# A change to a kernel

A Trainium2 kernel in Tile. Each change is traced through the code before it is run; then its result is given, and at the end why.

## The inputs

From the reference program:

~~~python
D_MODEL = 1024
BATCH = 1
SEQ = 1024
DEPTH = 1
CHUNK = 64
Q_BLOCK = 128
PLE_DIM = 256
FOX_HEADS = 8
FOX_HEAD_DIM = 64
FOX_WIDTH = FOX_HEADS * FOX_HEAD_DIM
RWKV_HEADS = 8
RWKV_HEAD_DIM = 64
RWKV_WIDTH = RWKV_HEADS * RWKV_HEAD_DIM
DECAY_LORA = 64
AAA_LORA = 64
GATE_LORA = 128
VRES_LORA = 32
D_FF = 2816
CONV_WIDTH = 3
N_BRANCH = 2
FOX_COLS = 3 * FOX_WIDTH + FOX_HEADS
RWKV_COLS = 3 * RWKV_WIDTH + DECAY_LORA + AAA_LORA + GATE_LORA
GATE_COLS = N_BRANCH * D_MODEL
N_IN = FOX_COLS + RWKV_COLS + GATE_COLS
RMS_EPS = 1e-6
GN_EPS = 64e-5
NEG_BIG = -1e30
kernel_name = "hybrid_fox_rwkv7_convffn_ple"
_first_inputs = setup_inputs
~~~

The reference program's inputs, by name, type and shape:

~~~text
x: float32 [1, 1024, 1024]
p: float32 [1, 1, 1024, 256]
g_mix: float32 [1, 1024]
w_in: float32 [1, 1024, 5384]
b_f: float32 [1, 8]
g_qnorm: float32 [1, 64]
g_knorm: float32 [1, 64]
mu_shift: float32 [1, 1792]
w_decay_up: float32 [1, 64, 512]
w0: float32 [1, 512]
w_aaa_up: float32 [1, 64, 512]
a0: float32 [1, 512]
w_gate_up: float32 [1, 128, 512]
k_k: float32 [1, 512]
k_a: float32 [1, 512]
r_k: float32 [1, 8, 64]
gn_g: float32 [1, 512]
gn_b: float32 [1, 512]
w_vres_down: float32 [0, 1024, 32]
w_vres_up: float32 [0, 32, 512]
v0: float32 [0, 512]
w_o_fox: float32 [1, 512, 1024]
w_o_rwkv: float32 [1, 512, 1024]
w_out: float32 [1, 1024, 1024]
g_ffn: float32 [1, 1024]
w_up: float32 [1, 1024, 5632]
conv_w: float32 [1, 3, 5632]
conv_b: float32 [1, 5632]
w_down: float32 [1, 2816, 1024]
g_ple: float32 [1, 1024]
w_ple_gate: float32 [1, 1024, 1024]
w_ple_up: float32 [1, 256, 1024]
~~~

## The kernel

This version passes the check below. Parts that the changes do not touch are left out, as marked.

~~~python
import numpy as np
import concourse.bass as bass
import concourse.tile as tile
from concourse import mybir
F32 = mybir.dt.float32
F32R = mybir.dt.float32r
BF16 = mybir.dt.bfloat16
AF = mybir.ActivationFunctionType
ALU = mybir.AluOpType
AX = mybir.AxisListType
PSUM = bass.MemoryType.PSUM
P = 128
T = 1024
D = 1024
NTB = T // P
NKB = D // P
C = 64
NC = T // C
HP = 4
DFF = 2816
NFB = DFF // P
RMS_EPS = 1e-6
GN_EPS = 64e-5
NEG = -1e30
EM05 = float(np.float32(np.exp(-0.5)))
O_Q, O_K, O_V, O_F = 0, 512, 1024, 1536
O_R = 1544
O_G = 1544 + 1792
(PC_MU, PC_A0, PC_KK, PC_KA, PC_RK, PC_GNG, PC_GNB, PC_QN, PC_KN) = (0, 14, 18, 22, 26, 30, 34, 38, 39)
PC_CW = 40
NPAR = 40 + 176
(X_V, X_GE, X_RE, X_GO, X_RO, X_R, X_BE, X_BO) = range(8)
NX = 8
def flat(gens):
    for g in gens:
        yield from g
def run(gen):
    for _ in gen:
        pass
def interleave(*parts):
    live = [[g, n, 0.0] for g, n in parts]
    while live:
        it = min(live, key=lambda e: e[2] / e[1])
        try:
            it[2] += next(it[0]) or 0.0
        except StopIteration:
            live.remove(it)
def merge(*gens):
    live = list(gens)
    while live:
        for g in list(live):
            try:
                yield next(g)
            except StopIteration:
                live.remove(g)
class Net:
    def __init__(self, tc, a, out, dbg=None):
        self.tc, self.nc, self.a, self.out = tc, tc.nc, a, out
        self.dbg = dbg or {}
        self.live = []
        self.wq = tc.nc.sync
    def dump(self, name, sb, idx=None):
        if name in self.dbg:
            d = self.dbg[name]
            self.nc.sync.dma_start(d if idx is None else d[idx], sb)
    def pool(self, name, bufs=1, space=None, side=None):
# ... lines 67 to 71 left out
        cm = self.tc.tile_pool(**kw)
        p = cm.__enter__()
        self.live.append(cm)
        def close():
            self.live.remove(cm)
            cm.__exit__(None, None, None)
        return p, close
    def consts(self, tmp):
        nc, a = self.nc, self.a
        cp = self.cp
        self.ident = cp.tile([P, P], F32, name="ident")
# ... lines 83 to 85 left out
        self.triu = cp.tile([P, P], F32, name="triu")
# ... lines 87 to 89 left out
        self.ones = cp.tile([P, P], F32, name="ones")
        nc.gpsimd.memset(self.ones, 1.0)
        self.bones = cp.tile([P, P], F32, name="bones")
# ... lines 93 to 95 left out
        self.ind2 = cp.tile([P, 2], F32, name="ind2")
        nc.vector.tensor_copy(self.ind2, self.bones[:, 0:128:64])
        self.tri = cp.tile([P, P], F32, name="tri")
        nc.vector.tensor_mul(self.tri, self.triu, self.bones)
        nc.vector.tensor_scalar(self.tri, self.tri, -EM05, None, op0=ALU.mult)
        self.smask = cp.tile([P, P], F32, name="smask")
# ... lines 102 to 109 left out
        cm = tmp.tile([P, P], F32, name="cm")
# ... lines 111 to 113 left out
        self.cmask = cp.tile([P, P], BF16, name="cmask")
        nc.vector.tensor_copy(self.cmask, cm)
        self.identb = cp.tile([P, P], BF16, name="identb")
        nc.vector.tensor_copy(self.identb, self.ident)
        self.par = cp.tile([P, NPAR], F32, name="par")
        self.omu = cp.tile([P, 14], F32, name="omu")
        self.oka = cp.tile([P, 4], F32, name="oka")
        self.qn8 = cp.tile([P, 1], F32, name="qn8")
        self.junk1 = cp.tile([P, 1], F32, name="junk1")
        nc.scalar.activation(self.junk1, self.ones[:, 0:1], AF.Sqrt)
        self.pend = cp.tile([P, HP, NC], F32, name="pend")
    def params(self, part, pool, psum):
        nc, a = self.nc, self.a
        at, n = ((0, 40), (40, 88), (128, 88))[part]
        rows = pool.tile([n, P], F32, name=f"rows{part}", tag=f"rows{part}", bufs=1)
# ... lines 129 to 136 left out
        elif part == 1:
            dma(rows, a["conv_w"][0:2, :].rearrange("j (n p) -> (j n) p", p=P))
        else:
            dma(rows[0:44, :], a["conv_w"][2:3, :].rearrange("j (n p) -> (j n) p", p=P))
            dma(rows[44:88, :], a["conv_b"].rearrange("(n p) -> n p", p=P))
        pt = psum.tile([P, 512], F32, name="ps", tag="ps")
        nc.tensor.transpose(pt[:, 0:n], rows, self.ident[0:n, 0:n])
        nc.vector.tensor_copy(self.par[:, at:at + n], pt[:, 0:n])
        if part == 0:
            nc.vector.tensor_scalar(self.omu, self.par[:, PC_MU:PC_MU + 14], -1.0, 1.0, op0=ALU.mult, op1=ALU.add)
            nc.vector.tensor_scalar(self.oka, self.par[:, PC_KA:PC_KA + 4], -1.0, 1.0, op0=ALU.mult, op1=ALU.add)
            nc.vector.tensor_scalar(self.qn8, self.par[:, PC_QN:PC_QN + 1], 0.125, None, op0=ALU.mult)
    def pc(self, at, j=0):
        return self.par[:, at + j:at + j + 1]
    def split(self, raw, H, L, eng=None):
        eng = eng or self.nc.vector
        n = raw.shape[1]
        parts = [(H, L, raw)]
        if len(raw.shape) == 3 and n * raw.shape[2] > 1024:
            parts = [(H[:, i:i + n // 2], L[:, i:i + n // 2], raw[:, i:i + n // 2]) for i in (0, n // 2)]
        for h, l, r in parts:
            self.nc.scalar.copy(h, r)
            eng.tensor_sub(l, r, h.bitcast(F32))
    def wload(self, src, pool=None, tag="w", bufs=None, eng=None, rbufs=None):
        nc, pool = self.nc, pool or self.wp
        k, n = src.shape[0] // P, src.shape[1]
        kw = {} if bufs is None else dict(bufs=bufs)
        raw = pool.tile([P, k, n], F32, name=tag + "r", tag=tag + "r", **(dict(bufs=rbufs) if rbufs else kw))
        self.wq.dma_start(raw, src.rearrange("(k p) n -> p k n", p=P))
        H = pool.tile([P, k, n], F32R, name=tag + "h", tag=tag + "h", **kw)
        L = pool.tile([P, k, n], F32R, name=tag + "l", tag=tag + "l", **kw)
        self.split(raw, H[:], L[:], eng)
        return H, L
    def mm3(self, ps, pairs):
        nc = self.nc
        n = len(pairs)
        for i, ((lh, ll), (rh, rl)) in enumerate(pairs):
            nc.tensor.matmul(ps, lhsT=lh, rhs=rh, start=(i == 0), stop=False)
            nc.tensor.matmul(ps, lhsT=lh, rhs=rl, start=False, stop=False)
            nc.tensor.matmul(ps, lhsT=ll, rhs=rh, start=False, stop=(i == n - 1))
    def gemmT(self, o, W, h):
        nc = self.nc
        (H, L), (hh, hl) = W, h
        for k in range(NKB):
            nc.tensor.matmul(o, lhsT=H[:, k, :], rhs=hh[:, k, :], start=(k == 0), stop=False)
            nc.tensor.matmul(o, lhsT=H[:, k, :], rhs=hl[:, k, :], start=False, stop=False)
            nc.tensor.matmul(o, lhsT=L[:, k, :], rhs=hh[:, k, :], start=False, stop=(k == NKB - 1))
            yield 0.65
    def rsqrt(self, y, m, tmp):
        nc = self.nc
        nc.scalar.activation(tmp, m, AF.Sqrt)
        nc.vector.reciprocal(y, tmp)
        nc.vector.tensor_mul(tmp, y, y)
        nc.vector.tensor_mul(tmp, tmp, m)
        nc.vector.tensor_scalar(tmp, tmp, -0.5, 1.5, op0=ALU.mult, op1=ALU.add)
        nc.vector.tensor_mul(y, y, tmp)
    def gain(self, name, g=None):
        if g is None:
            g = self.wp.tile([P, D], F32, name="wr", tag="wr")
        self.nc.sync.dma_start(g, self.a[name].rearrange("(o n) -> o n", o=1).broadcast_to([P, D]))
        return g
    def rms_scale(self, src, xn, stp):
        nc = self.nc
        st = stp.tile([P, 4], F32, name="nst", tag="nst", bufs=4)
        nc.scalar.activation(xn, src, AF.Square, accum_out=st[:, 0:1])
        nc.vector.tensor_scalar(st[:, 1:2], st[:, 0:1], 1.0 / D, RMS_EPS, op0=ALU.mult, op1=ALU.add)
        self.rsqrt(st[:, 2:3], st[:, 1:2], st[:, 3:4])
        return st[:, 2:3]
    def rmsT(self, tb, src, g, hT, xn, scale, pool=False):
        nc = self.nc
        if pool:
            nc.gpsimd.tensor_mul(xn, src, g)
            nc.vector.tensor_scalar(xn, xn, scale, None, op0=ALU.mult)
        else:
            nc.vector.scalar_tensor_tensor(xn, src, scale, g, op0=ALU.mult, op1=ALU.mult)
        self.turn(tb, xn, hT)
    def turn(self, tb, xn, hT):
        nc = self.nc
        hh, hl = hT[tb // 4]
        ts = slice((tb % 4) * P, (tb % 4) * P + P)
        for k4 in range(0, NKB, 4):
            ps = self.ps.tile([P, 512], F32, name="ps", tag="ps")
            for k in range(4):
                nc.tensor.transpose(ps[:, k * P:k * P + P], xn[:, (k4 + k) * P:(k4 + k) * P + P], self.ident)
            p3 = ps[:].rearrange("p (k t) -> p k t", t=P)
            nc.scalar.copy(hh[:, k4:k4 + 4, ts], p3)
            nc.vector.tensor_sub(hl[:, k4:k4 + 4, ts], p3, hh[:, k4:k4 + 4, ts].bitcast(F32))
    def norm_rows(self, tb, g, xn, stp):
        x = self.x1[tb]
        self.nc.vector.scalar_tensor_tensor(xn, x, self.rms_scale(x, xn, stp), g, op0=ALU.mult, op1=ALU.mult)
        return xn
    def norm(self, tb, g, hT, xn, stp):
        self.turn(tb, self.norm_rows(tb, g, xn, stp), hT)
    def htile(self, pool, name):
        return tuple(pool.tile([P, NKB, 512], F32R, name=name + x, tag=name + x, bufs=1) for x in "hl")
    def shift(self, ps, mi, zs):
        nc = self.nc
        nc.scalar.activation(zs, ps, AF.Copy, scale=self.omu[:, mi:mi + 1])
        nc.vector.scalar_tensor_tensor(zs[:, 1:T], ps[:, 0:T - 1], self.pc(PC_MU, mi), zs[:, 1:T],
                                       op0=ALU.mult, op1=ALU.add)
    def shifted(self, col, mi, zs):
        W = self.wload(self.a["w_in"][:, col:col + P])
        ps = self.zt.tile([P, T], F32, name="zt", tag="zt")
        for half in range(2):
            yield from self.gemmT(ps[:, half * 512:half * 512 + 512], W, self.hT[half])
        self.shift(ps, mi, zs)
    def lora(self, i, ps):
        nc, p0 = self.nc, self.p0
        if i == 0:
            self.dwT = p0.tile([65, T], F32, name="dwT")
            self.zda = p0.tile([P, T], F32, name="zda")
            nc.vector.memset(self.dwT[64:65, :], 1.0)
            self.shift(ps, 12, self.zda)
            nc.scalar.activation(self.dwT[0:64, :], self.zda[0:64, :], AF.Tanh)
        else:
            self.sdg = p0.tile([P, T], F32, name="sdg")
            self.shift(ps, 13, self.sdg)
            nc.scalar.activation(self.sdg, self.sdg, AF.Sigmoid)
    def lora_w(self):
        nc, a, p0 = self.nc, self.a, self.p0
        self.wd = p0.tile([65, 512], F32, name="wd")
        self.wa = p0.tile([P, 512], F32, name="wa")
        self.wg = p0.tile([P, 512], F32, name="wg")
# ... lines 260 to 271 left out
        self.yRd = [dt([P, T], F32, name=f"yRd{h}") for h in range(HP)]
        self.pud = dt([NTB, P, T], F32, name="pud")
        self.gBd = dt([NKB, P, T], F32, name="gBd")
        self.yFd = [dt([P, T], F32, name=f"yFd{h}") for h in range(HP)]
    def rwkv_pre(self, hp):
        nc, p1 = self.nc, self.p1
        t = lambda name, shape=(P, T), bufs=1: p1.tile(list(shape), F32, name=name, tag=name, bufs=bufs)
# ... lines 279 to 282 left out
        for half in range(2):
            cs = slice(half * 512, half * 512 + 512)
            ps = self.ps.tile([P, 512], F32, name="ps", tag="ps")
# ... lines 286 to 288 left out
        for half in range(2):
            ps = self.ps.tile([P, 512], F32, name="ps", tag="ps")
# ... lines 291 to 296 left out
        for half in range(2):
            cs = slice(half * 512, half * 512 + 512)
            ps = self.ps.tile([P, 512], F32, name="ps", tag="ps")
# ... lines 300 to 307 left out
        nps = self.ps.tile([P, 512], F32, name="ps", tag="ps")
        for tb in range(NTB):
            nc.tensor.matmul(nps[:, tb * 2:tb * 2 + 2], lhsT=sq[:, tb * P:tb * P + P], rhs=self.ind2,
                             start=True, stop=True)
        rn, rm, rt = t("rn", (P, 16)), t("rm", (P, 16)), t("rt", (P, 16))
        nc.vector.tensor_scalar(rm, nps[:, 0:16], 1e-24, None, op0=ALU.max)
        self.rsqrt(rn, rm, rt)
        rnb = t("tmp", bufs=2)
        nc.scalar.copy(rnb[:].rearrange("p (b d) -> p b d", d=64), rn[:].unsqueeze(2).broadcast_to([P, 16, 64]))
        kkn = t("kkn")
        for half in range(2):
            cs = slice(half * 512, half * 512 + 512)
            ps = self.ps.tile([P, 512], F32, name="ps", tag="ps")
# ... lines 321 to 325 left out
        AR = t("AR", (P, 2, NC, C))
        k3, P3 = kkn[:].rearrange("p (c t) -> p c t", t=C), Pi[:].rearrange("p (c t) -> p c t", t=C)
        nc.vector.scalar_tensor_tensor(AR[:, 0, :, 1:C], k3[:, :, 1:C], -1.0, P3[:, :, 0:C - 1], op0=ALU.mult, op1=ALU.mult)
        nc.vector.tensor_scalar(AR[:, 0, :, 0:1], k3[:, :, 0:1], -1.0, None, op0=ALU.mult)
        nc.vector.tensor_mul(AR[:, 1].rearrange("p c t -> p (c t)"), r, Pi)
        Xd = self.Xd[hp]
# ... lines 332 to 348 left out
        for half in range(2):
            cs = slice(half * 512, half * 512 + 512)
            ps = self.ps.tile([P, 512], F32, name="ps", tag="ps")
# ... lines 352 to 355 left out
        for half in range(2):
            ps = self.ps.tile([P, 512], F32, name="ps", tag="ps")
# ... lines 358 to 363 left out
        for half in range(2):
            cs = slice(half * 512, half * 512 + 512)
            ps = self.ps.tile([P, 512], F32, name="ps", tag="ps")
# ... lines 367 to 369 left out
        for g8 in range(2):
            c0 = g8 * 8
            cc = slice(c0, c0 + 8)
            for h in range(2):
                hr = (lo, hi)[h]
                sc = t("sc", (P, 2, 8, C), bufs=2)
                for g4 in range(2):
                    ps = self.ps.tile([P, 512], F32, name="ps", tag="ps")
# ... lines 378 to 386 left out
                if h == 0:
                    nc.sync.dma_start(Xd[hi, X_GE:X_GE + 2, cc, :], sc[hi])
                    nc.sync.dma_start(Xd[lo, X_RE, cc, :], sc[lo, 1])
                else:
                    nc.sync.dma_start(Xd[lo, X_GO:X_GO + 2, cc, :], sc[hi])
                    nc.sync.dma_start(Xd[hi, X_RO, cc, :], sc[lo, 1])
                yield 1.2
            bt = t("bt", (P, 2, 8, C), bufs=1)
            for g4 in range(2):
                ps = self.ps.tile([P, 512], F32, name="ps", tag="ps")
# ... lines 397 to 406 left out
    def tsolve(self, hp):
        nc, tp = self.nc, self.tp
        tA = tp.tile([P, 32, 32], F32, name="tA", tag="tA", bufs=1)
        tT = tp.tile([P, 16, 32], F32, name="tT", tag="tT", bufs=1)
        tX = tp.tile([P, 32, 16], F32, name="tX", tag="tX", bufs=1)
        tmp = tp.tile([P, 144], F32, name="tt", tag="tt", bufs=1)
# ... lines 413 to 437 left out
    def tmerge(self, hp, psum):
        nc, tp = self.nc, self.tp
        N = NC // 2
        Ad, Td, Ud, Wd = self.Ad[hp], self.Td[hp], self.Ud[hp], self.Wd[hp]
        rows = [slice(h * 64, h * 64 + 32) for h in range(2)]
        for half in range(2):
            M = tp.tile([P, 32, 32], F32, name="tA", tag="tA", bufs=1)[:].rearrange("p (n c) t -> p n c t", c=N)
            yS = tp.tile([P, 32, 16], F32, name="tX", tag="tX", bufs=1)
            yS = yS[:].rearrange("p a b -> p (a b)")[:, 0:N * 32].rearrange("p (c s) -> p c s", s=32)
            Ts = tp.tile([P, 16, 32], F32, name="tT", tag="tT", bufs=1)
# ... lines 448 to 463 left out
            for c in range(N):
                for r in rows:
                    nc.tensor.matmul(ps[r, 256 + c * 32:256 + c * 32 + 32], lhsT=yS[r, c, :], rhs=M[r, 2, c, :],
                                     start=True, stop=True)
            for h, r in enumerate(rows):
                nc.scalar.copy(Ts[r, 0:N].rearrange("p c t -> p (c t)"), ps[r, 256:512])
                nc.sync.dma_start(Wd[h, :, cs, :], Ts[r, 0:N])
            yield 2.0
    def tload(self, hp):
        nc, kp = self.nc, self.kp
        TT = kp.tile([P, NC, C], F32, name=f"TT{hp % 2}", tag=f"TT{hp % 2}", bufs=2)
        Td, Wd = self.Td[hp], self.Wd[hp]
        for h in range(2):
            r, r2, b = slice(h * 64, h * 64 + 32), slice(h * 64 + 32, h * 64 + 64), slice(h * 16, h * 16 + 16)
            nc.gpsimd.memset(TT[r2, :, 0:32], 0.0)
            nc.sync.dma_start(TT[r, :, 0:32], Td[0, b].rearrange("c s t -> s c t"))
            nc.sync.dma_start(TT[r2, :, 32:64], Td[1, b].rearrange("c s t -> s c t"))
            nc.sync.dma_start(TT[r, :, 32:64], Wd[h])
        return TT
    def chain(self, hps, side):
        nc, kp = self.nc, self.kp
# ... lines 485 to 488 left out
        def load(g):
            X = kp.tile([P, 2, NX + 3, G2, C], F32, name="X", tag="X", bufs=2)
            cs = slice(g * G2, g * G2 + G2)
            for i in two:
                Xd = self.Xd[hps[i]]
                nc.sync.dma_start(X[:, i, 2:NX + 1], Xd[:, 1:NX, cs, :])
                for r, k in ((lo, 0), (hi, NX + 1)):
                    nc.sync.dma_start(X[r, i, k:k + 2], Xd[r, 0:1, cs, :].broadcast_to([64, 2, G2, C]))
            for c in range(G2):
                Xs[g * G2 + c] = X[:, :, :, c, :]
        S = ((lo, NX + 1), (hi, 0))
        U = ((lo, NX + 2), (hi, 1))
# ... lines 501 to 506 left out
        at = lambda i, n: slice(n * 128 + i * 64, n * 128 + i * 64 + 64)
        for c in range(NC):
            if c % G2 == 0 and c + G2 < NC:
                load(c // G2 + 1)
            X = Xs[c]
            ch = self.chp.tile([P, 512], F32, name="ch", tag="ch")
            G = kp.tile([P, 128], F32, name="G", tag="G", bufs=1)
# ... lines 514 to 524 left out
            if c % 8 == 0:
                yps = [self.yp.tile([P, 512], F32, name="yps", tag="yps") for _ in two]
# ... lines 527 to 546 left out
    def rwkv_post(self, hp, half, yps):
        nc, kp = self.nc, self.kp
        t = lambda name, n=512: kp.tile([P, n], F32, name=name, tag=name, bufs=1)
        cs = slice(half * 512, half * 512 + 512)
# ... lines 551 to 558 left out
        ps = self.zp.tile([P, 512], F32, name="z", tag="z")
        nc.tensor.matmul(ps, lhsT=self.bones, rhs=y, start=True, stop=True)
# ... lines 561 to 563 left out
        vps = self.zp.tile([P, 512], F32, name="z", tag="z")
# ... lines 565 to 572 left out
        ps = self.zp.tile([P, 512], F32, name="z", tag="z")
# ... lines 574 to 583 left out
    def ft_(self, name, shape, bufs=1, dt=F32):
        return self.fp.tile(list(shape), dt, name=name, tag=name, bufs=bufs)
    def fox_w(self, hp):
        nc, a = self.nc, self.a
        t = lambda name, shape, dt=F32: self.fwp.tile(list(shape), dt, name=name, tag=name, bufs=1)
        WH, WL = t("fwh", (P, NKB, 392), F32R), t("fwl", (P, NKB, 392), F32R)
        for j, col in enumerate((O_Q, O_K, O_V)):
            raw = t("fwr", (P, NKB, P)) if j != 1 else self.gwp.tile([P, NKB, P], F32, name="gwr", tag="gwr", bufs=1)
            self.wq.dma_start(raw, a["w_in"][:, col + hp * P:col + hp * P + P].rearrange("(k p) n -> p k n", p=P))
            self.split(raw, WH[:, :, j * P:j * P + P], WL[:, :, j * P:j * P + P], nc.gpsimd if j == 1 else None)
        if hp == 0:
            rf = t("rf", (P, NKB, 8))
            self.wq.dma_start(rf, a["w_in"][:, O_F:O_F + 8].rearrange("(k p) n -> p k n", p=P))
            self.split(rf, WH[:, :, 384:392], WL[:, :, 384:392], nc.gpsimd)
        return WH, WL
    def fox_z(self, hp, W, res):
        nc, t = self.nc, self.ft_
        nf = 8 if hp == 0 else 0
        N = 384 + nf
        WH, WL = W
# ... lines 604 to 606 left out
        V = t("V", (P, NTB, 2, P), 2, F32R)
        res.extend((z, V))
        ft = t("ft", (P, NTB, 8)) if nf else None
        for tb in range(NTB):
            ps = self.zp.tile([P, 512], F32, name="z", tag="z")
            hh, hl = self.hT[tb // 4]
            ts = slice((tb % 4) * P, (tb % 4) * P + P)
            if tb == 0:
                for n, (hx, WX) in enumerate(((hh, WH), (hl, WH), (hh, WL))):
                    for k in range(NKB):
                        nc.tensor.matmul(ps[:, 0:N], lhsT=hx[:, k, ts], rhs=WX[:, k, 0:N], start=(n + k == 0),
                                         stop=(n + k == NKB + 1))
                    yield 1.3
            for k in range(NKB if tb else 0):
                o, f, l = ps[:, 0:N], k == 0, k == NKB - 1
                nc.tensor.matmul(o, lhsT=hh[:, k, ts], rhs=WH[:, k, 0:N], start=f, stop=False)
                nc.tensor.matmul(o, lhsT=hh[:, k, ts], rhs=WL[:, k, 0:N], start=False, stop=False)
                nc.tensor.matmul(o, lhsT=hl[:, k, ts], rhs=WH[:, k, 0:N], start=False, stop=l)
                if k % 2 == 1 and not l:
                    yield 0.98
            nc.scalar.copy(z[:, tb, :], ps[:, 0:256])
# ... lines 628 to 630 left out
            if nf:
                nc.scalar.copy(ft[:, tb, :], ps[:, 384:392])
            sq = t("sq", (P, 256), 2) if tb else sq0
            nc.scalar.activation(sq, ps[:, 0:256], AF.Square)
            nc.vector.tensor_reduce(ss[:, tb * 4:tb * 4 + 4], sq[:].rearrange("p (g d) -> p g d", d=64),
# ... lines 636 to 646 left out
    def fox_qk(self, z, res):
# ... lines 648 to 653 left out
        for half in range(2):
            cs = slice(half * 512, half * 512 + 512)
            pq = self.scp.tile([P, 512], F32, name="sc", tag="sc")
            for t4 in range(4):
                nc.tensor.transpose(pq[:, t4 * P:t4 * P + P], z[:, half * 4 + t4, 0:128], self.ident)
            for h, (own, oth) in enumerate(((lo, hi), (hi, lo))):
                nc.scalar.activation(q1[h][own, cs], pq[own], AF.Copy, scale=self.qn8[own])
                nc.vector.scalar_tensor_tensor(q1[h][oth, cs], pq[own], self.qn8[own], q1[h][own, cs].bitcast(F32),
                                               op0=ALU.mult, op1=ALU.subtract)
            yield 0.43
            pk = self.scp.tile([P, 512], F32, name="sc", tag="sc")
            for t4 in range(4):
                nc.tensor.transpose(pk[:, t4 * P:t4 * P + P], z[:, half * 4 + t4, 128:256], self.ident)
            for h, (own, oth) in enumerate(((lo, hi), (hi, lo))):
                g = self.par[own, PC_KN:PC_KN + 1]
                nc.scalar.activation(k1[h][own, cs], pk[own], AF.Copy, scale=g)
# ... lines 670 to 673 left out
    def fox_scores(self, h, g2, qk, cb, prs):
# ... lines 675 to 677 left out
        for i in (2 * g2, 2 * g2 + 1):
# ... lines 679 to 682 left out
            rb = t("rb", (P, 64), 4)
            prs.append((pr, rb))
            pieces = [(p0, min(nk, p0 + 512)) for p0 in range(0, nk, 512)]
            for n, (k0, k1e) in enumerate(pieces):
                ps = self.scp.tile([P, 512], F32, name="sc", tag="sc")
                o = ps[:, 0:k1e - k0]
                last = n == len(pieces) - 1
                nc.tensor.matmul(o, lhsT=q1[h][:, qs], rhs=k1[h][:, k0:k1e], start=True, stop=False)
                nc.tensor.matmul(o, lhsT=q1[h][own, qs], rhs=kl[own, k0:k1e], start=False, stop=not last)
                if last:
                    nc.tensor.matmul(ps[:, k1e - k0 - P:k1e - k0], lhsT=self.identb, rhs=self.cmask,
                                     start=False, stop=True)
                nc.vector.tensor_tensor_reduce(pr[:, k0:k1e], o, cb[:, k0:k1e], 1.0,
                                               -3e38 if n == 0 else st[:, n - 1:n], ALU.add, ALU.max,
                                               st[:, n:n + 1])
                if not last:
                    yield 0.43
            m = st[:, len(pieces) - 1:len(pieces)]
            nc.vector.tensor_scalar(st[:, 2:3], m, -1.0, None, op0=ALU.mult)
            nc.scalar.activation(pr[:, 0:nk], pr[:, 0:nk], AF.Exp, bias=st[:, 2:3], accum_out=st[:, 3:4])
            nc.vector.reciprocal(st[:, 4:5], st[:, 3:4])
            nc.gpsimd.tensor_copy(rb, st[:, 4:5].broadcast_to([P, 64]))
            yield (pieces[-1][1] - pieces[-1][0]) / 1200.0 + 0.06
    def fox_values(self, hp, h, g2, V, prs):
        nc, t = self.nc, self.ft_
        own = (slice(0, 64), slice(64, 128))[h]
        yps = self.pvp.tile([P, 512], F32, name="pv", tag="pv")
        nkb = 2 * g2 + 2
        def turn(m2):
            w = []
            ps = self.trp.tile([P, 512], F32, name="tr", tag="tr")
            col = 0
            for j in (2 * m2, 2 * m2 + 1):
                c0 = col
                for ii in range(2):
                    if j <= 2 * g2 + ii:
                        nc.tensor.transpose(ps[:, col:col + P], prs[ii][0][:, j * P:j * P + P], self.ident)
                        col += P
                w.append((j, c0, col))
            ph = t("ph", (P, 512), 2, F32R)
            pl = t("pl", (P, 512), 2, F32R)
            nc.scalar.copy(ph[:, 0:col], ps[:, 0:col])
            nc.vector.tensor_sub(pl[:, 0:col], ps[:, 0:col], ph[:, 0:col].bitcast(F32))
            return w, ph, pl
        nxt = turn(0)
        yield 0.43
# ... lines 729 to 749 left out
    def fox_att(self, hp, qk, V):
        before = None
        for h in range(2):
            cb = self.ft_("cb", (P, T), 2)
            self.nc.sync.dma_start(cb, self.cd[hp * 2 + h:hp * 2 + h + 1, :].broadcast_to([P, T]))
            for g2 in range(4):
                prs = []
                sc = self.fox_scores(h, g2, qk, cb, prs)
                if before is None:
                    yield from sc
                else:
                    yield from merge(sc, before)
                before = self.fox_values(hp, h, g2, V, prs)
        self.last = before
    def forget(self):
        nc, fp, ft = self.nc, self.fp, self.ft
        t = lambda name, shape: fp.tile(list(shape), F32, name=name, tag=name, bufs=1)
        bf = t("bf", (P, 8))
# ... lines 768 to 773 left out
        nc.scalar.activation(e, e, AF.Ln, bias=1.0)
        nc.vector.tensor_scalar(f2, f2, 0.0, None, op0=ALU.min)
        nc.vector.tensor_sub(f2, f2, e)
        pre = t("fpre", (P, NTB, 8))
        nc.vector.memset(pre[:, 0, :], 0.0)
        for tb in range(1, NTB):
# ... lines 780 to 782 left out
        ps = self.zp.tile([P, 512], F32, name="z", tag="z")
# ... lines 784 to 789 left out
        for half in range(2):
            pt = self.scp.tile([P, 512], F32, name="sc", tag="sc")
            for t4 in range(4):
                tb = half * 4 + t4
                nc.tensor.transpose(pt[0:8, t4 * P:t4 * P + P], c[:, tb * 8:tb * 8 + 8], self.ident)
            nc.scalar.copy(crow[:, half * 512:half * 512 + 512], pt[0:8, :])
        self.cd = self.tc.dram_tile([8, T], F32, name="cd")
        nc.sync.dma_start(self.cd, crow)
        self.dump("c", crow)
        yield 0.8
    def pools(self, *specs):
        made = [(at, *self.pool(at, bufs=n, space=PSUM)) for at, n in specs]
        for at, p, _ in made:
            setattr(self, at, p)
        return lambda: [c() for _, _, c in reversed(made)]
    def ysplit(self, src, hl, raws):
        for k in range(4):
            raw = raws()
            self.nc.sync.dma_start(raw, src[k])
            self.split(raw, hl[0][:, k, :], hl[1][:, k, :])
    def gate(self, br, j, sg, halves=(0, 1), mid=()):
        nc = self.nc
        col = O_G + br * D + j * P
        W = self.wload(self.a["w_in"][:, col:col + P])
        ps = self.zt.tile([P, T], F32, name="zt", tag="zt")
        for half in halves:
            yield from self.gemmT(ps[:, half * 512:half * 512 + 512], W, self.hT[half])
            yield from mid
            mid = ()
        nc.scalar.activation(sg, ps, AF.Sigmoid)
    def gate_early(self, j, zt=False, lag=0.0):
        nc = self.nc
        col = O_G + D + j * P
        W = self.wload(self.a["w_in"][:, col:col + P], pool=self.gwp, tag="gw", bufs=1)
        yield lag
        z = self.gwp.tile([P, T], F32, name="gz", tag="gz", bufs=1)
        if zt:
            pz = self.zt.tile([P, T], F32, name="zt", tag="zt")
        for half in range(2):
            cs = slice(half * 512, half * 512 + 512)
            ps = pz[:, cs] if zt else self.zp.tile([P, 512], F32, name="z", tag="z")
# ... lines 831 to 833 left out
    def branch_w(self, w, j):
        return (self.wload(self.a[w][:, j * P:j * P + P]), self.zt.tile([P, T], F32, name="zt", tag="zt"))
    def branch(self, Wps, ys):
        nc = self.nc
        (H, L), ps = Wps
        yh, yl = ys
        for half in range(2):
            cs = slice(half * 512, half * 512 + 512)
            for k in range(4):
                nc.tensor.matmul(ps[:, cs], lhsT=H[:, k, :], rhs=yh[:, k, cs], start=(k == 0), stop=False)
                nc.tensor.matmul(ps[:, cs], lhsT=H[:, k, :], rhs=yl[:, k, cs], start=False, stop=False)
                nc.tensor.matmul(ps[:, cs], lhsT=L[:, k, :], rhs=yh[:, k, cs], start=False, stop=(k == 3))
                yield 0.65
    def merge_fox(self, ys):
        yield from self.gate(0, 0, self.acc[0])
        for j in range(NKB):
            if j + 1 < NKB:
                yield from self.gate(0, j + 1, self.acc[j + 1])
            W = self.branch_w("w_o_fox", j)
            yield from self.branch(W, ys)
            self.nc.vector.tensor_mul(self.acc[j], self.acc[j], W[1])
    def merge_gates(self, gB, mid):
        for j in range(self.early, NKB):
            yield from self.gate(1, j, gB[j - self.early], *(((1, 0), mid) if j == NKB - 1 else ()))
    def merge_rwkv(self, j, gB, ps, mp):
        nc = self.nc
        H = mp.tile([P, T], F32R, name=f"mh{j}")
        L = mp.tile([P, T], F32R, name=f"ml{j}")
        n = 512 if j == NKB - 1 else T
        for c in range(0, T, n):
            cs = slice(c, c + n)
            nc.vector.tensor_mul(gB[j][:, cs], gB[j][:, cs], ps[:, cs])
            nc.vector.tensor_add(self.acc[j][:, cs], self.acc[j][:, cs], gB[j][:, cs])
            self.split(self.acc[j][:, cs], H[:, cs], L[:, cs])
        self.dump("merged", self.acc[j], j)
        return H, L
    def wout_w(self, ap, gp):
        nc = self.nc
        W = []
        for i in range(2):
            raw = gp.tile([P, 4, 256], F32, name=f"gB{i}", tag=f"gB{i}", bufs=1)
            nc.gpsimd.dma_start(raw, self.a["w_out"][i * 512:i * 512 + 512, 0:256].rearrange("(k p) n -> p k n", p=P))
            H, L = [ap.tile([P, 4, 256], F32, name=f"acc{j}", tag=f"acc{j}", bufs=1)[:].bitcast(F32R)
                    for j in (2 * i, 2 * i + 1)]
            self.split(raw, H, L)
            W += [(H[:, k, :], L[:, k, :]) for k in range(4)]
        return W
    def wout_next(self, q):
        H, L = self.wload(self.a["w_out"][:, q * 256:q * 256 + 256], pool=self.wo, tag="v", bufs=2, rbufs=1,
                          eng=self.nc.gpsimd)
        return [(H[:, k, :], L[:, k, :]) for k in range(NKB)]
    def wout(self, m, q, W, tb, pool):
        nc = self.nc
        cs = slice(q * 256, q * 256 + 256)
        ts = slice(tb * P, tb * P + P)
        ps = pool()[:, 0:256]
        self.mm3(ps, [((m[k][0][:, ts], m[k][1][:, ts]), W[k]) for k in range(NKB)])
        nc.vector.tensor_add(self.x1[tb][:, cs], self.x1[tb][:, cs], ps)
    def conv_w(self, fb):
        return self.wload(self.a["w_up"][:, fb * P:fb * P + P])
    def conv(self, ps, fb):
        nc = self.nc
        cw = lambda j: self.pc(PC_CW, j * 44 + fb)
        u = self.fp.tile([P, T], F32, name="uc", tag="uc", bufs=3)
        nc.scalar.activation(u, ps, AF.Identity, scale=cw(2), bias=self.pc(PC_CW + 132, fb))
        nc.vector.scalar_tensor_tensor(u[:, 1:T], ps[:, 0:T - 1], cw(1), u[:, 1:T], op0=ALU.mult, op1=ALU.add)
        nc.vector.scalar_tensor_tensor(u[:, 2:T], ps[:, 0:T - 2], cw(0), u[:, 2:T], op0=ALU.mult, op1=ALU.add)
        return u
    def down(self, ms, tb):
        ts = slice(tb * P, tb * P + P)
        for n in range(2):
            cs = slice(n * 512, n * 512 + 512)
            ps = self.ps.tile([P, 512], F32, name="ps", tag="ps")
            self.mm3(ps, [((mh[:, ts], ml[:, ts]), (W[0][:, cs], W[1][:, cs])) for (mh, ml), W in ms])
            self.nc.vector.tensor_add(self.x1[tb][:, cs], self.x1[tb][:, cs], ps)
    def ffn(self, hT, first):
        nc, a, fp = self.nc, self.a, self.fp
        GR = 2
        for f0 in range(0, NFB, GR):
            ms = []
            WH, WL = self.wload(a["w_down"][f0 * P:(f0 + GR) * P, :], pool=self.wo, tag="v", bufs=2, rbufs=1)
            for f in range(f0, f0 + GR):
                u = []
                for fb in (f, NFB + f):
                    if f == 0:
                        ps = first[fb // NFB]
                    else:
                        W = self.conv_w(fb)
                        ps = self.zt.tile([P, T], F32, name="zt", tag="zt")
                        for half in range(2):
                            run(self.gemmT(ps[:, half * 512:half * 512 + 512], W, hT[half]))
                    u.append(self.conv(ps, fb))
                if f == NFB - 1:
                    for tb in range(NTB):
                        self.down(before, tb)
                nc.scalar.activation(u[0], u[0], AF.Gelu_apprx_tanh)
                nc.vector.tensor_mul(u[0], u[0], u[1])
                mh = fp.tile([P, T], F32R, name="mh", tag="mh", bufs=3)
                ml = fp.tile([P, T], F32R, name="ml", tag="ml", bufs=3)
                self.split(u[0], mh[:], ml[:])
                ms.append(((mh, ml), (WH[:, f - f0, :], WL[:, f - f0, :])))
            if f0 + GR < NFB:
                if f0 + 2 * GR < NFB:
                    for tb in range(NTB):
                        self.down(ms, tb)
                else:
                    before = ms
        return ms
    def ple_p(self, pool, rows, pT):
        nc, a = self.nc, self.a
        pH, pL = [pool.tile([P, 2, T], F32R, name="hb" + x, tag="hb" + x, bufs=1) for x in "hl"]
        pT.extend((pH, pL))
        self.pu0 = self.wload(a["w_ple_up"][:, 0:512])
        for kb in range(2):
            pin = rows()[:].rearrange("p (b d) -> p b d", d=P)
            nc.sync.dma_start(pin, a["p"][:, kb * P:kb * P + P].rearrange("(b q) d -> q b d", q=P))
            ps = self.zt.tile([P, T], F32, name="zt", tag="zt")
            for tb in range(NTB):
                nc.tensor.transpose(ps[:, tb * P:tb * P + P], pin[:, tb, :], self.ident)
            nc.scalar.copy(pH[:, kb, :], ps)
            nc.vector.tensor_sub(pL[:, kb, :], ps, pH[:, kb, :].bitcast(F32))
            yield 0.9
    def ple_up(self, pH, pL, rows):
        nc, a = self.nc, self.a
        U = [self.pu0, self.wload(a["w_ple_up"][:, 512:1024])]
        for tb in range(NTB):
            ts = slice(tb * P, tb * P + P)
            ps = self.zt.tile([P, T], F32, name="zt", tag="zt")
            for i in range(2):
                self.mm3(ps[:, i * 512:i * 512 + 512],
                         [((pH[:, k, ts], pL[:, k, ts]), (U[i][0][:, k, :], U[i][1][:, k, :])) for k in range(2)])
                yield 1.28
            row = rows()
            nc.scalar.copy(row, ps)
            nc.sync.dma_start(self.pud[tb], row)
    def ple_w(self, q):
        return self.wload(self.a["w_ple_gate"][:, q * 256:q * 256 + 256], pool=self.wo, tag="v", bufs=2, rbufs=1)
    def ple(self, q, tb, hT, pu, W):
        nc = self.nc
        cs = slice(q * 256, q * 256 + 256)
        ts = slice(tb * P, tb * P + P)
        hh, hl = hT[tb // 4]
        t2 = slice((tb % 4) * P, (tb % 4) * P + P)
        pg = self.zt.tile([P, T], F32, name="zt", tag="zt")[:, 0:256]
        self.mm3(pg, [((hh[:, k, t2], hl[:, k, t2]), (W[0][:, k, :], W[1][:, k, :])) for k in range(NKB)])
        sg = self.ep.tile([P, 256], F32, name="sg", tag="sg", bufs=2)
        nc.scalar.activation(sg, pg, AF.Sigmoid)
        nc.vector.tensor_mul(sg, sg, pu[tb][:, cs])
        nc.vector.tensor_add(sg, sg, self.x1[tb][:, cs])
        (nc.gpsimd if q < 3 else nc.sync).dma_start(self.out[ts, cs], sg)
    def build(self, stop=99):
        self.body(stop)
        for cm in reversed(self.live):
            cm.__exit__(None, None, None)
    def body(self, stop):
        nc, a = self.nc, self.a
        self.cp, _ = self.pool("const")
        hA, close_hA = self.pool("hA")
        hB, close_hB = self.pool("hB")
        self.hT = [self.htile(hA, "ha"), self.htile(hB, "hb")]
        self.wp, close_wp = self.pool("w1", bufs=2, side="right")
        xp, close_x = self.pool("x0", side="left")
        self.consts(xp)
        close_ps = self.pools(("ps", 4), ("zt", 2))
        W, xs = [], []
        for tb in range(NTB):
            xt = xp.tile([P, D], F32, name="xt", tag="xt", bufs=NTB)
            nc.sync.dma_start(xt, a["x"][tb * P:tb * P + P, :])
            xs.append(xt)
            if tb == 1:
                g = xp.tile([P, D], F32, name="g")
                self.gain("g_mix", g)
        xn = {}
        def norm1(tbs):
            for tb in tbs:
                for t in range(tb, min(tb + 2, NTB)):
                    if t not in xn:
                        xn[t] = xp.tile([P, D], F32, name="nx", tag="nx", bufs=3)
                        xn[t] = xn[t], self.rms_scale(xs[t], xn[t], xp)
                self.rmsT(tb, xs[tb], g, self.hT, *xn[tb], tb % 2 == 1)
                yield 1.7
        run(norm1(range(0, 3)))
        W = [self.wload(a["w_in"][:, col:col + P]) for col in (O_R + 1536, O_R + 1664)]
        run(norm1(range(3, 4)))
        zl = [self.zt.tile([P, T], F32, name="zt", tag="zt") for _ in range(2)]
# ... lines 1019 to 1036 left out
        for hp in range(HP):
            side = [(self.tsolve(hp - 1), 40.0)] if hp else []
            if hp == HP - 1:
                side.append((self.gate_early(0, True, 35.0), 45.4))
            interleave((self.rwkv_pre(hp), 36.2), *side)
        close_ps()
# ... lines 1043 to 1046 left out
        self.fwp, close_fwp = self.pool("foxw", side="right")
        self.fp, close_fp = self.pool("fox", side="right")
        zV, qk = [], []
        self.tlag = 12.0
        z_tile = lambda: self.zp.tile([P, 512], F32, name="z", tag="z")
        interleave((self.fox_z(0, self.fox_w(0), zV), 31.5), (self.tsolve(HP - 1), 22.0))
        interleave((flat([[3.0], merge(self.forget(), self.fox_qk(zV[0], qk))]), 5.7), (self.gate_early(1), 10.4))
        for hp in range(HP):
            att = self.fox_att(hp, qk, zV[1])
            if hp + 1 < HP:
                zV, qk = [], []
                interleave((att, 23.0), (self.fox_z(hp + 1, self.fox_w(hp + 1), zV), 31.5),
                           *([(flat([self.tmerge(2 * hp - 2, z_tile), self.tmerge(2 * hp - 1, z_tile)]), 24.0)] if hp else []))
                interleave((merge(self.last, flat([[0.0] * 3, self.fox_qk(zV[0], qk)])), 6.0), (self.gate_early(hp + 2), 10.4))
            else:
                n = HP + 1
                interleave((att, 23.0), (flat([self.gate_early(j) for j in range(n, self.early)]),
# ... lines 1064 to 1074 left out
        def beside(gen, side):
            for cost in gen:
                yield cost
                if side:
                    try:
                        yield next(side[0])
                    except StopIteration:
                        side.pop(0)
        def chain():
            side = []
            for hps in ((0, 1), (2, 3)):
                yield from beside(self.chain(hps, side), side)
            yield from flat(side)
        yp, close_yp = self.pool("yF", side="right")
        ys = lambda pool, name: [pool.tile([P, 4, T], F32R, name=name + x, tag=name + x, bufs=1) for x in "hl"]
        yR = []
        def gates():
            yF = ys(yp, "yF")
            acc_tile = lambda j: ap.tile([P, T], F32, name=f"acc{j}", tag=f"acc{j}", bufs=1)
            rows = {j: acc_tile(j) for j in (4, 5, 0, 1, 6, 7, 2, 3)}
            self.ysplit(self.yFd, yF, iter([rows[j] for j in (4, 5, 6, 7)]).__next__)
            self.acc = [acc_tile(j) for j in range(NKB)]
            yield from self.merge_fox(yF)
            close_yp()
            self.gp, self.close_gp = self.pool("gB", side="right")
            gB_tile = lambda j: self.gp.tile([P, T], F32, name=f"gB{j}", tag=f"gB{j}", bufs=1)
            tiles = [gB_tile(j) for j in reversed(range(NKB))][::-1]
            self.gB = tiles[self.early:]
            turn = []
            def stage():
                turn.append(0)
                return gB_tile(len(turn) % 4 + 1)
            pT = []
            yield from self.merge_gates(self.gB, self.ple_p(hB, stage, pT))
# ... lines 1109 to 1113 left out
            for j in range(self.early):
                nc.sync.dma_start(self.gB[j], self.gBd[j])
                nc.scalar.activation(self.gB[j], self.gB[j], AF.Sigmoid)
        interleave((chain(), self.cw), (gates(), 125.0 + 10.4 * (NKB - self.early) + 22.3))
        gB, close_gp = self.gB, self.close_gp
        self.wq = nc.sync
        close_kp()
        close_hB()
        if stop == 2:
            return
        mp, close_mp = self.pool("m", side="left")
        close_ps()
        close_ps = self.pools(("ps", 2), ("zt", 3))
        m = []
        for j in range(NKB):
            W = self.branch_w("w_o_rwkv", j)
            run(self.branch(W, yR))
            m.append(self.merge_rwkv(j, gB, W[1], mp))
            if j == 3:
                W0 = self.wout_w(ap, self.gp)
        close_gp()
        close_ap()
        self.wo, _ = self.pool("wo", side="right")
        xp1, _ = self.pool("x1", side="right")
        self.x1 = [xp1.tile([P, D], F32, name=f"x1_{tb}") for tb in reversed(range(NTB))][::-1]
        W1 = self.wout_next(1)
        for cs in (slice(0, 256), slice(256, D)):
            for tb in range(NTB):
                nc.gpsimd.dma_start(self.x1[tb][:, cs], self.a["x"][tb * P:tb * P + P, cs])
        z_tile = lambda: self.zt.tile([P, T], F32, name="zt", tag="zt")
        s_tile = lambda: self.ps.tile([P, 512], F32, name="ps", tag="ps")
        for tb in range(NTB):
            self.wout(m, 0, W0, tb, (z_tile, s_tile)[tb % 2])
        W2 = self.wout_next(2)
        for tb in range(NTB):
            self.wout(m, 1, W1, tb, (z_tile, s_tile)[tb % 2])
        W3 = self.wout_next(3)
        hT = [self.htile(hA, "ha"), None]
        g = self.gain("g_ffn")
        tmp, _ = self.pool("nt", side="right")
        tmp2, close_tmp2 = self.pool("nt2", side="right")
        rows = lambda tb: self.norm_rows(tb, g, (tmp, tmp2)[tb % 2].tile([P, D], F32, name="nx", tag="nx", bufs=1), tmp)
        xn = []
        for tb in range(NTB + 3):
            if tb < NTB:
                self.wout(m, 2, W2, tb, z_tile)
            if tb >= 3:
                self.wout(m, 3, W3, tb - 3, z_tile)
                self.dump("x1", self.x1[tb - 3], tb - 3)
            if 5 <= tb <= 9:
                xn.append(rows(tb - 5))
            if 5 <= tb <= 8:
                self.turn(tb - 5, xn[tb - 5], hT)
        if stop == 4:
            return
        close_tmp2()
        close_mp()
        hB, _ = self.pool("h2", side="left")
        hT[1] = self.htile(hB, "hb")
        self.fp, _ = self.pool("ffn", side="left")
        self.ep, _ = self.pool("ple", side="left")
        def norm2():
            for tb in range(4, 8):
                if tb >= 5:
                    xn.append(self.norm_rows(tb, g, self.fp.tile([P, D], F32, name="uc", tag="uc", bufs=3), self.ep))
                self.turn(tb, xn[tb], hT)
                yield 1.7
        W = [self.conv_w(fb) for fb in (0, NFB)]
        first = [self.zt.tile([P, T], F32, name="zt", tag="zt") for _ in range(2)]
        interleave((flat([self.gemmT(first[i][:, 0:512], W[i], hT[0]) for i in range(2)]), 10.4), (norm2(), 6.8))
        for i in range(2):
            run(self.gemmT(first[i][:, 512:1024], W[i], hT[1]))
        ms = self.ffn(hT, first)
        pu = []
        for tb in range(NTB):
            tag = ("uc", "uc", "uc", "mh", "ml", "mh", "ml", "mh")[tb]
            pt = self.fp.tile([P, T], F32 if tag == "uc" else F32R, name=tag, tag=tag, bufs=3)
            pt = pt[:].bitcast(F32)
            nc.sync.dma_start(pt, self.pud[tb])
            pu.append(pt)
        g = self.gain("g_ple")
        W = self.ple_w(0)
        xn = self.wo.tile([P, 2, D], F32, name="vr", tag="vr", bufs=1)
        hT = [self.htile(hA, "ha"), self.htile(hB, "hb")]
        for i in range(NTB + 4):
            if i < NTB:
                self.down(ms, i)
                self.dump("x2", self.x1[i], i)
            if 0 <= i - 2 < NTB:
                self.norm(i - 2, g, hT, xn[:, i % 2, :], self.ep)
            if i >= NTB:
                self.ple(0, i - NTB, hT, pu, W)
        for q in range(4):
            Wn = self.ple_w(q + 1) if q < 3 else None
            for tb in range(0 if q else 4, NTB):
                self.ple(q, tb, hT, pu, W)
            W = Wn
_INS = ["x", "p", "g_mix", "w_in", "b_f", "g_qnorm", "g_knorm", "mu_shift", "w_decay_up", "w0", "w_aaa_up", "a0",
        "w_gate_up", "k_k", "k_a", "r_k", "gn_g", "gn_b", "w_o_fox", "w_o_rwkv", "w_out", "g_ffn", "w_up",
        "conv_w", "conv_b", "w_down", "g_ple", "w_ple_gate", "w_ple_up"]
def lay(inputs):
    out = {}
    for name in _INS:
        v = np.ascontiguousarray(inputs[name])
        if name == "p":
            v = v[0, 0]
        else:
            v = v[0]
        if name == "r_k":
            v = v.reshape(-1)
        out[name] = np.ascontiguousarray(v)
    return out
def kernel(**inputs):
    import concourse.bacc as bacc
    from concourse.bass_utils import run_bass_kernel_spmd
    arrays = lay(inputs)
    nc = bacc.Bacc("TRN2", target_bir_lowering=False, num_devices=1)
    aps = {n: nc.dram_tensor("in_" + n, v.shape, mybir.dt.from_np(v.dtype), kind="ExternalInput").ap()
           for n, v in arrays.items()}
    out = nc.dram_tensor("out_0", (T, D), F32, kind="ExternalOutput").ap()
    with tile.TileContext(nc) as tc:
        Net(tc, aps, out).build()
    r = run_bass_kernel_spmd(nc, [{"in_" + n: v for n, v in arrays.items()}], core_ids=[0])
    return np.asarray(r.results[0]["out_0"]).reshape(1, T, D)
~~~

## The check

Each version is built for the chip and then run in the instruction-level simulator with its race detector on. The run must end, and the outputs must be finite and agree with the reference within bounds. A version can fail by a data race, a semaphore race, a deadlock, NaN or inf, wrong values, a read of memory that it has not written, or a refusal by the build. The simulator fills memory that was never written with NaN and refuses most reads of bytes that still belong to an earlier tile. Tile gives a tile its slot at its first write; tiles of one tag take their slots in the order in which the code first writes them, while other ready work may be reordered; a deadlock over slots is found when the kernel is built.

## Change 1, to the kernel above

~~~diff
--- before.py
+++ after.py
@@ -899,13 +899,16 @@
         nc.vector.scalar_tensor_tensor(u[:, 1:T], ps[:, 0:T - 1], cw(1), u[:, 1:T], op0=ALU.mult, op1=ALU.add)
         nc.vector.scalar_tensor_tensor(u[:, 2:T], ps[:, 0:T - 2], cw(0), u[:, 2:T], op0=ALU.mult, op1=ALU.add)
         return u
-    def down(self, ms, tb):
+    def down(self, ms, tb, z=None):
         ts = slice(tb * P, tb * P + P)
         for n in range(2):
             cs = slice(n * 512, n * 512 + 512)
-            ps = self.ps.tile([P, 512], F32, name="ps", tag="ps")
+            ps = self.ps.tile([P, 512], F32, name="ps", tag="ps") if z is None else z[:, cs]
             self.mm3(ps, [((mh[:, ts], ml[:, ts]), (W[0][:, cs], W[1][:, cs])) for (mh, ml), W in ms])
-            self.nc.vector.tensor_add(self.x1[tb][:, cs], self.x1[tb][:, cs], ps)
+            if z is None:
+                self.nc.vector.tensor_add(self.x1[tb][:, cs], self.x1[tb][:, cs], ps)
+        if z is not None:
+            self.nc.vector.tensor_add(self.x1[tb], self.x1[tb], z)
     def ffn(self, hT, first):
         nc, a, fp = self.nc, self.a, self.fp
         GR = 2
@@ -925,7 +928,7 @@
                     u.append(self.conv(ps, fb))
                 if f == NFB - 1:
                     for tb in range(NTB):
-                        self.down(before, tb)
+                        self.down(before[:1], tb)
                 nc.scalar.activation(u[0], u[0], AF.Gelu_apprx_tanh)
                 nc.vector.tensor_mul(u[0], u[0], u[1])
                 mh = fp.tile([P, T], F32R, name="mh", tag="mh", bufs=3)
@@ -938,7 +941,7 @@
                         self.down(ms, tb)
                 else:
                     before = ms
-        return ms
+        return before[1:] + ms
     def ple_p(self, pool, rows, pT):
         nc, a = self.nc, self.a
         pH, pL = [pool.tile([P, 2, T], F32R, name="hb" + x, tag="hb" + x, bufs=1) for x in "hl"]
@@ -967,7 +970,14 @@
             nc.scalar.copy(row, ps)
             nc.sync.dma_start(self.pud[tb], row)
     def ple_w(self, q):
-        return self.wload(self.a["w_ple_gate"][:, q * 256:q * 256 + 256], pool=self.wo, tag="v", bufs=2, rbufs=1)
+        H, L = self.wload(self.a["w_ple_gate"][:, q * 256:q * 256 + 256], pool=self.wo, tag="v", bufs=2, rbufs=1)
+        return [(H[:, k, :], L[:, k, :]) for k in range(NKB)]
+    def ple_w0(self):
+        W = []
+        for i in range(2):
+            H, L = self.wload(self.a["w_ple_gate"][i * 512:i * 512 + 512, 0:256])
+            W += [(H[:, k, :], L[:, k, :]) for k in range(4)]
+        return W
     def ple(self, q, tb, hT, pu, W):
         nc = self.nc
         cs = slice(q * 256, q * 256 + 256)
@@ -975,10 +985,10 @@
         hh, hl = hT[tb // 4]
         t2 = slice((tb % 4) * P, (tb % 4) * P + P)
         pg = self.zt.tile([P, T], F32, name="zt", tag="zt")[:, 0:256]
-        self.mm3(pg, [((hh[:, k, t2], hl[:, k, t2]), (W[0][:, k, :], W[1][:, k, :])) for k in range(NKB)])
+        self.mm3(pg, [((hh[:, k, t2], hl[:, k, t2]), W[k]) for k in range(NKB)])
         sg = self.ep.tile([P, 256], F32, name="sg", tag="sg", bufs=2)
         nc.scalar.activation(sg, pg, AF.Sigmoid)
-        nc.vector.tensor_mul(sg, sg, pu[tb][:, cs])
+        nc.vector.tensor_mul(sg, sg, pu[q, tb])
         nc.vector.tensor_add(sg, sg, self.x1[tb][:, cs])
         (nc.gpsimd if q < 3 else nc.sync).dma_start(self.out[ts, cs], sg)
     def build(self, stop=99):
@@ -1184,20 +1194,20 @@
         for i in range(2):
             run(self.gemmT(first[i][:, 512:1024], W[i], hT[1]))
         ms = self.ffn(hT, first)
-        pu = []
-        for tb in range(NTB):
-            tag = ("uc", "uc", "uc", "mh", "ml", "mh", "ml", "mh")[tb]
-            pt = self.fp.tile([P, T], F32 if tag == "uc" else F32R, name=tag, tag=tag, bufs=3)
-            pt = pt[:].bitcast(F32)
-            nc.sync.dma_start(pt, self.pud[tb])
-            pu.append(pt)
+        pu = {}
+        for i, tag in enumerate(("uc", "uc", "uc", "mh", "mh", "mh", "uc", "uc")):
+            q, b = i // 2, i % 2 * 4
+            pt = self.fp.tile([P, 4, 256], F32, name=tag, tag=tag, bufs=3)
+            nc.sync.dma_start(pt, self.pud[b:b + 4, :, q * 256:q * 256 + 256].rearrange("b p n -> p b n"))
+            for j in range(4):
+                pu[q, b + j] = pt[:, j, :]
         g = self.gain("g_ple")
-        W = self.ple_w(0)
+        W = self.ple_w0()
         xn = self.wo.tile([P, 2, D], F32, name="vr", tag="vr", bufs=1)
         hT = [self.htile(hA, "ha"), self.htile(hB, "hb")]
         for i in range(NTB + 4):
             if i < NTB:
-                self.down(ms, i)
+                self.down(ms, i, None if i == 1 else z_tile())
                 self.dump("x2", self.x1[i], i)
             if 0 <= i - 2 < NTB:
                 self.norm(i - 2, g, hT, xn[:, i % 2, :], self.ep)
~~~

### Trace

**Step 1, the diff in order.**
- `down`: optional `z`, a two-bank PSUM tile. Both 512-column halves go into it, then one [128,1024] add into `x1[tb]`.
- `ffn`: the last in-loop flush uses `before[:1]`, and the return is `before[1:] + ms`. Touches tags `mh`, `ml` (3 slots each) and `vh`, `vl` (2 each).
- `ple_w`: returns a list of 8 pairs. New `ple_w0`: two [128,4,256] loads on `wr`, `wh`, `wl` (2 slots each).
- `ple`: indexes `W[k]` and `pu[q, tb]`.
- Body: `pu` becomes 8 tiles [128,4,256], five on `uc` and three on `mh`. The first gate weight comes from `ple_w0`. The final downs use `z_tile()` except for i = 1.

**Step 2, is every FFN block added exactly once?** NFB = 22, GR = 2. For f0 = 0, `f0 + 2 * GR` = 4 < 22, so f = 0,1 are flushed. A middle trip, f0 = 8, flushes 8,9. At f0 = 16, 20 < 22, so 16,17 are flushed. At f0 = 18, 22 < 22 is false, so `before` = [18,19]. At f0 = 20, f = 21, the flush adds 18. The return is [19] + [20,21]. Each block is added once.

**Step 3, `mh`/`ml` slots.** Before f = 21 allocates, 18, 19 and 20 fill three slots. `self.down(before[:1], tb)` for all eight tb stands before the `mh` of 21, and after it nothing reads block 18. Its slot is free for 21, and 19, 20, 21 stay live. `before[:1]` is enough to avoid a slot cycle.

**Step 4, down weights.** Block 19 reads `WH[:, 1, :]` of the f0 = 18 load, now live through the final loop. The f0 = 20 load holds the other `vh`/`vl` slot. Does any v-tag weight load come before the final downs? `ple_w0` uses `wp`, and `xn` uses only `vr` (8192 bytes, same as a raw load), whose last reader is the f0 = 20 split. `ple_w(1)` follows the loop, when both weight slots have been released. No cycle.

**Step 5, PSUM.** `z_tile` was rebound before `wout` to `self.zt.tile([P, T], ...)`; the pools then are `ps` 2 banks and `zt` 3 x 2 = 8 banks. A `z` is 4096 bytes: `z[:, 0:512]` and `z[:, 512:1024]` each fill one bank. Each half starts with `start=(i == 0)` and runs 9 matmuls; per the Trainium skill's PSUM page, the first flag clears only the bank containing the output, so half 1 does not disturb half 0. The add takes one PSUM input and one SBUF input, legal for VectorE, and reads the full tile, so Tile orders it after both groups. At i = 1, `z is None` adds per half. Neither path adds twice: the final add is under `if z is not None`. Trips i = 0, 2 and 7 all write all 1024 columns.

**Step 6, `ple_w0`.** Rows 0:512 and 512:1024 of columns 0:256 give k = 4, n = 256. In `split`, 4*256 = 1024 is not > 1024, so there is one part, and H and L are fully written. The list order is k = 0..3 then 4..7, matching `hh[:, k, t2]`. Tile size is 4*256*4 = 4096 bytes, as for [P,8,128]. `wh`/`wl` need two slots: the conv weights of f = 21 release them after their gemms. `wr`: `g` holds one slot through norm 7; raw 0 takes the other, its split frees it, and raw 1 takes it. Slots come from a free pool, so raw 1 need not wait for `g`. Even a wait for `g` would end, since no norm reads `W`.

**Step 7, `pu` mapping.** i = 0..7 give (q,b) = (0,0),(0,4),(1,0),(1,4),(2,0),(2,4),(3,0),(3,4): all 32 keys. The source `pud[b:b+4, :, cols]`, viewed p b n, has shape [128,4,256], like the destination; `pt[:, j, :]` is row block b+j, columns of q. The partition is dim 0 on the SBUF side, runs are 1 KiB, and both sides are F32, so HWDGE does no cast. `ple_up` writes each `self.pud[tb]` from a full row. The call to it lies in left-out lines of `gates`, but that producer is untouched and Tile tracks the DRAM tile.

**Step 8, can the `pu` slots lock?** The `mh` loads (i = 3,4,5) wait for down(ms,7), the last reader of 19, 20, 21. The sixth load, `uc` i = 6, waits for tile 0, last read by ple(0,3); i = 7 waits for another `uc` release, at the latest tile 1 after ple(0,7). Those ple calls need `g` and `W`, whose sync DMAs stand later in the code. Would a strictly ordered sync queue lock? Yes, if the slot-blocked DMA were placed first. But Tile places an instruction when its slot can be had and lets other ready work go ahead; first writes of one tag keep order. `gain`, the `wr` loads and `vr` are other tags. The earlier code already relied on this: its second `mh` load waited for down(ms,7), whose `ps` tiles come after those of `turn(0)`, which needs the later `g` DMA. So placement around a blocked load is established, not assumed.

**Step 9, does the chain end?** conv 21, then `uc` 0,1,2; downs 0..7 interleaved with norms; `mh` 3,4,5; ple(0,0..3) frees tile 0 for i = 6; ple(0,4..7) frees tile 1 for i = 7. ple(1,·) reads tiles 2 and 3, ple(2,·) tiles 4 and 5, ple(3,·) tiles 6 and 7. No ple with q < 3 reads 6 or 7. The chain is acyclic.

**Step 10, dtype and space.** `mh` now has F32 and F32R tiles of one size. Tags are sized to the largest tile, 4096 bytes, so nothing grows. `pt` F32 is read by VectorE only, in `tensor_mul(sg, sg, pu[q, tb])`, [128,256] on both inputs. No F32R matmul reads these bytes as F32.

**Step 11, `turn` and `ple` neighbours.** `turn` (partly left out) takes `ps`; down at i = 1 takes two `ps` tiles in code order, each released by its own add. `pg` takes `zt` after the last `z`. The add into `x1` precedes norm i-2 in code, so the read after write is tracked.

**Step 12, weighing.** No fault was found. The riskiest access is the `uc` load i = 6 into the slot of a tile whose readers come later in the code; it closes because ple(0,·) reads only `pu[0, tb]`, and its own loads are on other tags. A smaller risk is an unseen builder rule on mixed dtypes in a tag. The forecast is a pass.

Verdict before the run: it passes the check (chance of passing: 88 in 100).

### Result

The version passed the check.

## Why change 1 passed

A near version deadlocked:

~~~text
DeadlockException: Deadlock detected!
Tile mh_14728 (needed by I-14730, InstTensorCopy from kernel.py::158) is waiting for a slot of tag 'mh' (without tag= or offset=, a tile's tag is its name) of pool 'ffn' (bufs=3); all of that tag's slots are held by mh_14348, mh_14472, mh_14604.
Tile uc_14736 (needed by I-14737, InstDMACopy from kernel.py::1199) is waiting for a slot of tag 'uc' (without tag= or offset=, a tile's tag is its name) of pool 'ffn' (bufs=3); all of that tag's slots are held by uc_14663, uc_14732, uc_14734.
[cut]
~~~

From that version to this one:

~~~diff
--- before.py
+++ after.py
@@ -927,4 +927,7 @@
                             run(self.gemmT(ps[:, half * 512:half * 512 + 512], W, hT[half]))
                     u.append(self.conv(ps, fb))
+                if f == NFB - 1:
+                    for tb in range(NTB):
+                        self.down(before[:1], tb)
                 nc.scalar.activation(u[0], u[0], AF.Gelu_apprx_tanh)
                 nc.vector.tensor_mul(u[0], u[0], u[1])
@@ -939,5 +942,5 @@
                 else:
                     before = ms
-        return before + ms
+        return before[1:] + ms
     def ple_p(self, pool, rows, pT):
         nc, a = self.nc, self.a
@@ -986,5 +989,5 @@
         sg = self.ep.tile([P, 256], F32, name="sg", tag="sg", bufs=2)
         nc.scalar.activation(sg, pg, AF.Sigmoid)
-        nc.vector.tensor_mul(sg, sg, pu[tb][:, cs])
+        nc.vector.tensor_mul(sg, sg, pu[q, tb])
         nc.vector.tensor_add(sg, sg, self.x1[tb][:, cs])
         (nc.gpsimd if q < 3 else nc.sync).dma_start(self.out[ts, cs], sg)
@@ -1192,11 +1195,11 @@
             run(self.gemmT(first[i][:, 512:1024], W[i], hT[1]))
         ms = self.ffn(hT, first)
-        pu = []
-        for tb in range(NTB):
-            tag = ("uc", "uc", "uc", "mh", "ml", "mh", "ml", "mh")[tb]
-            pt = self.fp.tile([P, T], F32 if tag == "uc" else F32R, name=tag, tag=tag, bufs=3)
-            pt = pt[:].bitcast(F32)
-            nc.sync.dma_start(pt, self.pud[tb])
-            pu.append(pt)
+        pu = {}
+        for i, tag in enumerate(("uc", "uc", "uc", "mh", "mh", "mh", "uc", "uc")):
+            q, b = i // 2, i % 2 * 4
+            pt = self.fp.tile([P, 4, 256], F32, name=tag, tag=tag, bufs=3)
+            nc.sync.dma_start(pt, self.pud[b:b + 4, :, q * 256:q * 256 + 256].rearrange("b p n -> p b n"))
+            for j in range(4):
+                pu[q, b + j] = pt[:, j, :]
         g = self.gain("g_ple")
         W = self.ple_w0()
~~~

The easiest place to break is the release of block 18's `mh`/`ml` slots. These tags have `bufs=3`, and blocks 18, 19 and 20 fill them before block 21 allocates. What keeps it right is `self.down(before[:1], tb)`, placed under `if f == NFB - 1:` ahead of the `mh` tile of block 21. For all eight `tb` it finishes with block 18, and `return before[1:] + ms` leaves exactly blocks 19, 20 and 21 for the final loop.

The near version had no such flush and returned `before + ms`, four blocks. Its message shows the result: `mh_14728`, needed by I-14730, an `InstTensorCopy` (the `scalar.copy` in `split`), waits while `mh_14348`, `mh_14472` and `mh_14604` hold all three slots. Each final `down` reads all four blocks and holds its PSUM tile until its add, and the PSUM slots run out before the eighth, so the last readers of block 18 need block 21 first: a cycle.

The `uc_14736` line likely follows from this. `uc_14732` and `uc_14734` fit two earlier `pud` loads. `uc_14663` fits the product `u[0]`, which the blocked split still has to read.

The rule, from the message and the stated slot behaviour, is that a slot comes free only after its tile's last reader, so for at least one of the tiles that hold the tag's slots, no reader may need the tile that is waiting.

On a chip. No chip run of this version is shown, and a pass in the simulator leaves that open.

The trace in hindsight. The forecast was right. Step 3 decided it: three blocks are live, and block 18 is flushed before block 21 takes its slot. Step 2 supports it, with every block added once. The pass settles the doubt in steps 8 and 9 about the late `uc` loads, and the doubt in step 12 about F32 and F32R tiles sharing `mh`, as far as the builder goes.

Two phrases are false. Step 8 calls the `uc` load i = 6 the sixth load; counted from i = 0 it is the seventh, and the argument does not change. Step 11 says "`turn` (partly left out)", but the `turn` method that `norm` calls is printed in full: two `ps` tiles per call, since `range(0, NKB, 4)` has two trips. Step 7 rested on the left-out call of `ple_up`.

To carry over. When a change keeps more blocks for a later accumulation, count the tiles live at the last allocation against the tag's `bufs`, and check that the last reader of at least one tile that holds a slot does not also need the tile being allocated.
